# A change to a kernel

A Trainium2 kernel in Tile for eight cores. Each change is traced through the code before it is run; then its result is given, and at the end why.

## The inputs

From the reference program:

~~~python
D_MODEL = 1024
BATCH = 1
SEQ = 1024
DEPTH = 2
SSM_HEADS = 16
SSM_HEAD_DIM = 64
SSM_INNER = SSM_HEADS * SSM_HEAD_DIM
SSM_GROUPS = 2
SSM_STATE = 128
SSM_CONV = 5
SSM_CHUNK = 128
SSM_XBC = SSM_INNER + 2 * SSM_GROUPS * SSM_STATE
POOL_WIDTH = D_MODEL
POOL_WINDOWS = (2, 4, 8, 16)
POOL_GROUP = POOL_WIDTH // len(POOL_WINDOWS)
EVEN_IN = SSM_INNER + SSM_XBC + 2 * SSM_HEADS + POOL_WIDTH
EVEN_MIX = SSM_INNER + POOL_WIDTH
ATT_HEADS = 8
ATT_HEAD_DIM = 64
ATT_BLOCK = 128
REL_BUCKETS = 32
REL_MAX_DIST = 128
FF = 2816
FF_CONV = 3
EPS = 1e-6
N_EVEN = (DEPTH + 1) // 2
N_ODD = DEPTH // 2
kernel_name = 'hybrid_ssd_pool_diffattn_encoder'
~~~

The reference program's inputs, by name, type and shape, before any split over the cores:

~~~text
x: bfloat16 [1, 1024, 1024]
c: bfloat16 [1, 1024]
norm_g: bfloat16 [2, 4, 1024]
w_ada: bfloat16 [2, 1024, 6144]
b_ada: bfloat16 [2, 6144]
e_w_in: bfloat16 [1, 1024, 3616]
e_conv_w: bfloat16 [1, 5, 1536]
e_conv_b: bfloat16 [1, 1536]
e_dt_bias: bfloat16 [1, 2, 16]
e_a_log: bfloat16 [1, 2, 16]
e_d_skip: bfloat16 [1, 16]
e_ssm_norm: bfloat16 [1, 1024]
e_pool_w: bfloat16 [1, 4, 256, 256]
e_pool_scale: bfloat16 [1, 1024]
e_w_out: bfloat16 [1, 2048, 1024]
o_w_qkv: bfloat16 [1, 1024, 3072]
o_lam_q1: bfloat16 [1, 64]
o_lam_k1: bfloat16 [1, 64]
o_lam_q2: bfloat16 [1, 64]
o_lam_k2: bfloat16 [1, 64]
o_subln: bfloat16 [1, 128]
o_w_o: bfloat16 [1, 1024, 1024]
rel_table: bfloat16 [32, 8]
f_w_up: bfloat16 [2, 1024, 5632]
f_conv_w: bfloat16 [2, 3, 2816]
f_conv_b: bfloat16 [2, 2816]
f_w_down: bfloat16 [2, 2816, 1024]
~~~

## The kernel

This version passes the check below. Parts that the changes do not touch are left out, as marked.

~~~python
import math
import ml_dtypes
import numpy as np
import concourse.bass as bass
from concourse import mybir
BF = mybir.dt.bfloat16
F32 = mybir.dt.float32
A = mybir.AluOpType
AF = mybir.ActivationFunctionType
AX = mybir.AxisListType
G8 = [list(range(8))]
P = 128
KC = 8
W0, W1, W2 = 132, 130, 128
UW = 148
FFT = 22
EPS = 1e-6
NRING = 6
LAM_INIT = 0.8 - 0.6 * math.exp(-0.3 * 1)
def input_shard_spec():
    return {}
def _bucket(rel):
    n = np.abs(rel)
    nf = np.maximum(n, 1).astype(np.float32)
    large = 8 + (np.log(nf / np.float32(8)) / np.float32(math.log(16)) * np.float32(8)).astype(np.int32)
    large = np.minimum(large, 15)
    return (rel > 0) * 16 + np.where(n < 8, n, large)
def _const_tables():
    b16 = ml_dtypes.bfloat16
    i = np.arange(P)
    t, s = i[:, None], i[None, :]
    mats = [t == s, t + s == P - 1, t > s, t < s, t <= s, t >= s, np.ones((P, P))]
    cm = np.concatenate([m.astype(np.float32) for m in mats], axis=1).astype(b16)
    rel = np.arange(512) - 255
    onehot = np.zeros((32, 512), np.float32)
    onehot[_bucket(rel), np.arange(512)] = 1.0
    qt = np.arange(8)[:, None]
    kt = (np.arange(1024) // P)[None, :]
    far = np.concatenate([kt > qt + 1, kt < qt - 1, ], axis=1).astype(np.float32)
    qhot = (qt == kt).astype(np.float32)
    far = np.concatenate([far, qhot], axis=1)
    inv = np.ones((8, 4, W0), np.float32)
    for r in range(8):
        pos = r * P - 2 + np.arange(W0)
        for g, w in enumerate((2, 4, 8, 16)):
            cnt = np.clip(pos - w // 2 + w, 0, 1024) - np.clip(pos - w // 2, 0, 1024)
            inv[r, g] = 1.0 / np.maximum(cnt, 1)
    edge = np.ones((8, 4), np.float32)
    edge[0, 0] = 0.0
    edge[7, 1] = 0.0
    edge[0::4, 2] = 0.0
    edge[3::4, 3] = 0.0
    return cm, onehot.astype(b16), far.astype(b16), inv.reshape(8, 4 * W0), edge
def kernel(tc, ins, outs, dbg=None):
    nc = tc.nc
    V, S, T, Q, SY = nc.vector, nc.scalar, nc.tensor, nc.gpsimd, nc.sync
    out = outs[0]
    pid = nc.partition_id()
    grp = pid // 4
    qtr = pid % 4
    cm_np, oh_np, far_np, inv_np, edge_np = _const_tables()
    cm_d = nc.inline_tensor(cm_np, name="cm_table")
    oh_d = nc.inline_tensor(oh_np, name="onehot_table")
    far_d = nc.inline_tensor(far_np, name="far_table")
    inv_d = nc.inline_tensor(inv_np, name="invcnt_table")
    edge_d = nc.inline_tensor(edge_np, name="edge_table")
    frow_d = nc.dram_tensor("frow_scratch", [1, 512], BF, kind="Internal")
    def D(name, ap):
        if dbg is not None:
            dbg(nc, name, ap)
    with (
        tc.sbuf_pool(name="cst", bufs=1) as cp,
        tc.sbuf_pool(name="wgt", bufs=1) as wp,
        tc.sbuf_pool(name="ring", bufs=NRING) as rp,
        tc.sbuf_pool(name="act", bufs=1) as ap_,
        tc.sbuf_pool(name="tmp", bufs=2) as tp,
        tc.psum_pool(name="ps", bufs=4) as pp,
        tc.psum_pool(name="pb", bufs=2) as pb,
    ):
        def bank(dt=F32):
            n = 512 if dt == F32 else 1024
            return pp.tile([P, n], dt, name="bank")
        def big():
            return pb.tile([P, 1024], F32, name="big")
        def hold(dma, first):
            tc.add_manual_dep(dma.ins, first.ins.name, mybir.DependencyInfo(mybir.DependencyClass.Sync, mybir.DependencyReason.DATA), reason="queue order")
        def act_set(name):
            tc.keep_in_program_order(S.preload_act_table_set(name))
        SILU, LNEXP = "silu_and_others", "natural_log_exp_and_others"
        act_set(SILU)
        v0r = cp.tile([P, P], BF, name="v0r")
        V.memset(v0r[:], 0.0)
        ba = ins["b_ada"][:, :]
        SY.dma_start(out=v0r[0:8, :], in_=ins["c"][0, :].rearrange("(r p) -> r p", p=P))
        SY.dma_start(out=v0r[8:10, :], in_=ba[0, bass.ds(pid * 256, 256)].rearrange("(r p) -> r p", p=P))
        SY.dma_start(out=v0r[10:18, :], in_=ins["norm_g"][0, 0, :].rearrange("(r p) -> r p", p=P))
        cm = cp.tile([P, 7 * P], BF, name="cm")
        SY.dma_start(out=cm[:, 0:256], in_=cm_d[:, 0:256])
        ident, jflip = cm[:, 0:128], cm[:, 128:256]
        MF, MB = cm[:, 256:384], cm[:, 384:512]
        RF, RB = cm[:, 512:640], cm[:, 640:768]
        ones = cm[:, 768:896]
        wad = ins["w_ada"]
        wA = ap_.tile([P, KC, 256], BF, name="wA", tag="s4a")
        SY.dma_start(out=wA[:], in_=wad[0, :, bass.ds(pid * 256, 256)].rearrange("(k p) n -> p k n", p=P))
        xtb = ap_.tile([P, 8, 1024], BF, name="xtb", tag="bigB")
        xt = [xtb[:, i, :] for i in range(8)]
        for i in range(8):
            SY.dma_start(out=xt[i], in_=ins["x"][0, P * i:P * i + P, :])
        win_ = ins["e_w_in"]
        wsm = wp.tile([P, KC, 5, P], BF, name="wsm", tag="wsm")
        wb = [wsm[:, :, i, :] for i in range(5)]
        wdt = wp.tile([P, KC, 4], BF, name="wdt")
        def win_load(dst, off, n):
            return SY.dma_start(out=dst, in_=win_[0, :, bass.ds(off, n)].rearrange("(k p) n -> p k n", p=P))
        epsc = cp.tile([P, 1], F32, name="epsc")
        V.memset(epsc[:], EPS)
        def tvec(rows, name):
            ps = bank(BF)
            T.transpose(ps[:, 0:P], rows[:], ident)
            t = cp.tile([P, P], F32, name=name)
            V.tensor_copy(t[:], ps[:, 0:P])
            return t
        v0 = tvec(v0r, "v0")
        cs = cp.tile([P, 8], BF, name="cs")
        S.activation(cs[:], v0[:, 0:8], AF.Silu)
        act_set(LNEXP)
        def ada(wt, nch, bias, dst):
            ps = bank()
            for q in range(nch):
                for k in range(KC):
                    T.matmul(ps[:, q:q + 1], wt[:, k, P * q:P * q + P], cs[:, k:k + 1], start=k == 0, stop=k == KC - 1)
            return V.tensor_tensor(dst, ps[:, 0:nch], bias, A.add)
        def bcast_all(dst, src, pat):
            with tc.collective(replica_groups=G8, shared_outs=[dst], sems=1) as cc:
                (rv,) = cc.sems
                n = cc.remote_dma_broadcast_einops(dst, src, remote_sem=rv, repeat=pat)
                cc.wait_inc(rv, n, acquire=[dst])
        def a2a(dst, src):
            with tc.collective(replica_groups=G8, shared_outs=[dst], sems=1) as cc:
                (rv,) = cc.sems
                n = cc.remote_dma_broadcast_einops(dst, src, remote_sem=rv, rearrange="R p S f -> S p R f")
                cc.wait_inc(rv, n, acquire=[dst])
        def windows(t, w):
            a = t[:]
            return bass.AP(a.tensor, a.offset, [a.ap[0], [P, 8], [1, w]])
        mAs = cp.tile([P, 2], F32, name="mAs")
        mod_a = ada(wA, 2, v0[:, 8:10], mAs[:])
        mA = cp.tile([P, 8, 2], F32, name="mA")
        bcast_all(mA[:], mAs[:], "R p f -> S p R f")
        mAv = mA[:].rearrange("p a b -> p (a b)")
        v3r = cp.tile([P, P], BF, name="v3r")
        V.memset(v3r[:], 0.0)
        smr = cp.tile([1, 8], BF, name="smr")
        def later(out, in_, q=SY):
            d = q.dma_start(out=out, in_=in_)
            hold(d, mod_a)
            return d
        edge = cp.tile([P, 4], F32, name="edge")
        hold(win_load(wb[2], grp * P + 2048, P), mod_a)
# ... lines 161 to 181 left out
        v1r = cp.tile([P, P], BF, name="v1r")
# ... lines 183 to 187 left out
        invc = cp.tile([P, 4, W0], F32, name="invc")
        later(invc[:].rearrange("p a b -> p (a b)"), inv_d[bass.ds(pid, 1), :].broadcast_to([P, 4 * W0]))
        plw = wp.tile([P, 4, 2, 256], BF, name="plw")
        for g in range(4):
            later(plw[:, g], ins["e_pool_w"][0, g].rearrange("(k p) n -> p k n", p=P))
        dsk = cp.tile([P, 1], BF, name="dsk")
        for h in range(2):
            later(dsk[64 * h:64 * h + 64, :], ins["e_d_skip"][:, bass.ds(pid * 2 + h, 1)].broadcast_to([64, 1]))
        lamr = cp.tile([1, 4, 64], BF, name="lamr")
        for j, nm in enumerate(("o_lam_q1", "o_lam_k1", "o_lam_q2", "o_lam_k2")):
            later(lamr[:, j, :], ins[nm][:, :])
        xo = ap_.tile([P, 1024], BF, name="xo", tag="ypad")
        later(xo[:], ins["x"][0, bass.ds(pid * P, P), :])
        xh = ap_.tile([4, 1024], BF, name="xh", tag="btk")
        later(xh[0:2, :], ins["x"][0, bass.ds((pid * P + 1022) % 1024, 2), :])
        later(xh[2:4, :], ins["x"][0, bass.ds((pid * P + P) % 1024, 2), :])
        v2r = cp.tile([P, P], BF, name="v2r")
        fcw = ins["f_conv_w"][:, :, :].rearrange("l w (r p) -> (l w r) p", p=P)
        later(v2r[:], fcw[0:128, :])
        relc = cp.tile([32, 1], BF, name="relc")
        later(relc[:], ins["rel_table"][:, bass.ds(pid, 1)])
        oneh = cp.tile([32, 512], BF, name="oneh")
        later(oneh[:], oh_d[:, :])
        stream = []
        def ring_src(shape, parts):
            stream.append((shape, parts))
            return len(stream) - 1
# ... lines 215 to 220 left out
        def ff_stream(l):
            wu = ins["f_w_up"][l].rearrange("(k p) n -> p k n", p=P)
            wd = ins["f_w_down"][l].rearrange("(j p) n -> p j n", p=P)
            up = [ring_src([2, KC, 256], [(m, wu[:, :, 2816 * m + 256 * b:2816 * m + 256 * b + 256]) for m in range(2)]) for b in range(11)]
            dn = [ring_src([min(4, FFT - 4 * b), 1024], [(slice(None), wd[:, 4 * b:min(4 * b + 4, FFT), :])]) for b in range(6)]
            return up, dn
# ... lines 227 to 231 left out
        def ring_done(n, first=None, upto=NRING):
            while len(loaded) < min(n + upto, len(stream)):
                shape, parts = stream[len(loaded)]
                raw = rp.tile([P, 4096], BF, name="rg")
                a, b = shape[0], int(np.prod(shape[1:]))
                v = raw[:, 0:a * b].rearrange("p (a b) -> p a b", a=a)
                if len(shape) == 3:
                    v = v.rearrange("p a (k n) -> p a k n", k=shape[1])
                for sl, src in parts:
                    d = SY.dma_start(out=v[:, sl], in_=src)
                    if first is not None:
                        hold(d, first)
                loaded.append(v)
        ssq = cp.tile([P, 8], F32, name="ssq")
        rst = cp.tile([P, 8], F32, name="rst")
        dgx = ap_.tile([P, 8, P], BF, name="dgx", tag="hnorm")
        hm = ap_.tile([P, KC, 1028], BF, name="hm", tag="bigA")
        Q.memset(hm[:, :, 0:2], 0.0)
        Q.memset(hm[:, :, 1026:1028], 0.0)
        for hf in range(2):
            c4 = slice(4 * hf, 4 * hf + 4)
            for i in range(4 * hf, 4 * hf + 4):
                sq = tp.tile([P, 1024], BF, name="sqx", tag="t2k", bufs=6)
# ... lines 255 to 262 left out
            lnv = tp.tile([P, 4], F32, name="lnv")
# ... lines 264 to 276 left out
        gs_a = cp.tile([P, 8], F32, name="gs_a")
        V.scalar_tensor_tensor(gs_a[:], mAv[:, 8:16], 1.0, v0[:, 10:18], A.add, A.mult)
        shb = cp.tile([P, 8], BF, name="shb")
        V.tensor_copy(shb[:], mAv[:, 0:8])
        bin_ = cp.tile([P, 5], F32, name="bin_")
        dtb = cp.tile([P, 4], F32, name="dtb")
        def fold(b):
            ps = bank()
            for k in range(KC):
                T.matmul(ps[:, 0:1], wb[b][:, k, :], shb[:, k:k + 1], start=k == 0, stop=k == KC - 1)
            V.tensor_copy(bin_[:, b:b + 1], ps[:, 0:1])
            for k in range(KC):
                (V if b in (3, 2) else Q).tensor_scalar(wb[b][:, k, :], wb[b][:, k, :], gs_a[:, k:k + 1], 1.0, A.mult, A.mult)
        def fold_dt():
            ps = bank()
            T.matmul(ps[:, 0:4], ones[0:1, :], smr[:, 0:4], start=True, stop=False)
            for k in range(KC):
                T.matmul(ps[:, 0:4], shb[:, k:k + 1].broadcast_to([P, P]), wdt[:, k, :], start=False, stop=k == KC - 1)
            V.tensor_copy(dtb[:], ps[:, 0:4])
            V.tensor_tensor(wdt[:], wdt[:], gs_a[:].unsqueeze(2).broadcast_to([P, KC, 4]), A.mult)
        upad = ap_.tile([P, 1044], BF, name="upad")
        Q.memset(upad[:, 0:10], 0.0)
        Q.memset(upad[:, 1034:1044], 0.0)
        preb = ap_.tile([P, 3, 1028], BF, name="preb", tag="pre")
        pre = [preb[:, i, :] for i in range(3)]
        post = [ap_.tile([P, 1024], BF, name=f"post{i}") for i in range(3)]
# ... lines 303 to 306 left out
        zs = ap_.tile([P, 1024], BF, name="zs", tag="zs")
        def project(b, hf):
            ps = bank()
            for k in range(KC):
                T.matmul(ps[:], wb[b][:, k, :], hm[:, k, 2 + 512 * hf:514 + 512 * hf], start=k == 0, stop=k == KC - 1)
            return ps
        def project_pre(b):
            for hf in range(2):
                ps = project(b, hf)
                V.tensor_scalar(pre[b - 1][:, 2 + 512 * hf:514 + 512 * hf], ps[:], bin_[:, b:b + 1], None, A.add)
        def conv(i):
            for hf in range(2):
                ps = bank()
                for w in range(5):
                    T.matmul(ps[:], cdg[:, 5 * i + w, :], pre[i][:, 512 * hf + w:512 * hf + w + 512], start=w == 0, stop=w == 4)
                S.activation(post[i][:, 512 * hf:512 * hf + 512], ps[:], AF.Silu, bias=v3[:, 35 + i:36 + i])
        fold(2)
        fold(3)
        v3 = tvec(v3r, "v3")
        cdg = ap_.tile([P, 15, P], BF, name="cdg", tag="xa")
        for i in range(15):
            V.tensor_scalar(cdg[:, i, :], ident, v3[:, 20 + i:21 + i], None, A.mult)
        preq = ap_.tile([P, 2, 260], BF, name="preq", tag="og")
        for n in range(2):
            ps = bank()
            for k in range(KC):
                T.matmul(ps[:, 0:260], wb[2 + n][:, k, :], hm[:, k, bass.ds(qtr * 256, 260)], start=k == 0, stop=k == KC - 1)
            V.tensor_scalar(preq[:, n, :], ps[:, 0:260], bin_[:, 2 + n:3 + n], None, A.add)
        fold(4)
        fold(1)
        fold(0)
        V.tensor_scalar(preq[:, :, 0:2], preq[:, :, 0:2], edge[:, 2:3], None, A.mult)
        V.tensor_scalar(preq[:, :, 258:260], preq[:, :, 258:260], edge[:, 3:4], None, A.mult)
        act_set(SILU)
        bcq = ap_.tile([P, 2, 256], BF, name="bcq", tag="sq_o")
        ps = bank()
        for n in range(2):
            for w in range(5):
                T.matmul(ps[:, 256 * n:256 * n + 256], cdg[:, 5 + 5 * n + w, :], preq[:, n, w:w + 256], start=w == 0, stop=w == 4)
            bc_op = S.activation(bcq[:, n, :], ps[:, 256 * n:256 * n + 256], AF.Silu, bias=v3[:, 36 + n:37 + n])
        act_set(LNEXP)
        bcall = ap_.tile([P, 8, 2, 256], BF, name="bcall", tag="acts")
        bcast_all(bcall[:].rearrange("p r n t -> p r (n t)"), bcq[:].rearrange("p n t -> p (n t)"), "R p f -> S p R f")
        ring_done(0, first=bc_op, upto=3)
        fold_dt()
        ps = bank()
# ... lines 353 to 356 left out
        dtv = cp.tile([P, 2, 8, 2], F32, name="dtv")
        dta = cp.tile([P, 32], F32, name="dta")
        dtm = cp.tile([P, 32], F32, name="dtm")
        dtr = cp.tile([P, 2, 8, 2], F32, name="dtr")
        dtf = dtv[:].rearrange("p d c h -> p (d c h)")
        V.tensor_tensor(dtr[:], dtp, dtb[:].rearrange("p (d h) -> p d h", d=2).unsqueeze(2).broadcast_to([P, 2, 8, 2]), A.add)
        dtrf = dtr[:].rearrange("p d c h -> p (d c h)")
        alp = bank()
        T.matmul(alp[:, 0:4], ones[0:1, :], smr[:, 4:8], start=True, stop=True)
        negA = cp.tile([P, 4], F32, name="negA")
        S.activation(negA[:], alp[:, 0:4], AF.Exp)
        V.tensor_scalar(dtm[:], dtrf, 0.0, None, A.max)
        V.scalar_tensor_tensor(dta[:], dtm[:], -2.0, dtrf, A.mult, A.add)
        S.activation(dta[:], dta[:], AF.Exp)
        S.activation(dta[:], dta[:], AF.Ln, bias=1.0)
        V.tensor_tensor(dtf, dtm[:], dta[:], A.add)
        abf = cp.tile([P, 2, 8, 2], BF, name="abf")
        for d in range(2):
            V.scalar_tensor_tensor(abf[:, d], dtv[:, d], -1.0, negA[:, 2 * d:2 * d + 2].unsqueeze(1).broadcast_to([P, 8, 2]), A.mult, A.mult)
        D("dt", dtf)
        av = [abf[:, d].rearrange("p c h -> p (c h)") for d in range(2)]
        for hf in range(2):
            ps = project(4, hf)
            u_op = V.tensor_scalar(upad[:, 10 + 512 * hf:522 + 512 * hf], ps[:], bin_[:, 4:5], None, A.add)
        ually = ap_.tile([P, 8, UW], BF, name="ually")
        a2a(ually[:], windows(upad, UW))
        ring_done(0, first=u_op)
        RE = ap_.tile([P, 2, 2, 16, P], BF, name="RE", tag="bigB")
        Rm, Ec = RE[:, 0], RE[:, 1]
        Q.tensor_tensor(Rm[:, 1], RB.unsqueeze(1).broadcast_to([P, 16, P]), av[1].unsqueeze(2).broadcast_to([P, 16, P]), A.mult)
        V.tensor_tensor(Rm[:, 0], RF.unsqueeze(1).broadcast_to([P, 16, P]), av[0].unsqueeze(2).broadcast_to([P, 16, P]), A.mult)
        dcp = bank()
        for d in range(2):
            T.matmul(dcp[:, 16 * d:16 * d + 16], (MF, MB)[d], av[d], start=True, stop=True)
        T.matmul(dcp[:, 32:64], ones, abf[:].rearrange("p d c h -> p (d c h)"), start=True, stop=True)
        dec = cp.tile([P, 64], F32, name="dec")
        S.activation(dec[:], dcp[:, 0:64], AF.Exp)
        cdec = dec[:, 32:64].rearrange("p (d c h) -> p d c h", d=2, c=8)
        dtd = cp.tile([P, 32], F32, name="dtd")
        V.tensor_tensor(dtd[:], dtf, dec[:, 0:32], A.mult)
        Es = ap_.tile([P, 16, P], BF, name="Es", tag="s4a")
        for d in range(2):
            for q in range(4):
                ps = bank()
                T.matmul(ps[:], ones, Rm[:, d, 4 * q:4 * q + 4, :], start=True, stop=True)
                S.activation(Ec[:, d, 4 * q:4 * q + 4, :].rearrange("p a b -> p (a b)"), ps[:], AF.Exp)
        for q in range(4):
            ps = bank()
            T.matmul(ps[:], MF, Rm[:, 0, 4 * q:4 * q + 4, :], start=True, stop=False)
            T.matmul(ps[:], MB, Rm[:, 1, 4 * q:4 * q + 4, :], start=False, stop=True)
            S.activation(Es[:, 4 * q:4 * q + 4, :].rearrange("p a b -> p (a b)"), ps[:], AF.Exp)
        project_pre(1)
        for n in range(2):
            V.tensor_copy(post[1 + n][:].rearrange("p (q t) -> p q t", q=4), bcall[:, bass.ds(grp * 4, 4), n, :])
        bps = bank(BF)
        for c in range(8):
            T.transpose(bps[:, P * c:P * c + P], Bt[:, P * c:P * c + P], ident)
        btk = ap_.tile([P, 8, P], BF, name="btk", tag="btk")
        S.copy(btk[:].rearrange("p a b -> p (a b)"), bps[:])
        CBm = ap_.tile([P, 2, 8, P], BF, name="CBm", tag="CBm")
        for q in range(2):
            ps = bank()
            for c in range(4):
                cc = 4 * q + c
                T.matmul(ps[:, P * c:P * c + P], Bt[:, P * cc:P * cc + P], Ct[:, P * cc:P * cc + P], start=True, stop=True)
            for d in range(2):
                V.tensor_tensor(CBm[:, d, 4 * q:4 * q + 4, :], ps[:].rearrange("p (a b) -> p a b", b=P), (RF, RB)[d].unsqueeze(1).broadcast_to([P, 4, P]), A.mult)
        Mm, Cs = RE[:, 0], RE[:, 1]
        for d in range(2):
            V.tensor_tensor(Mm[:, d].rearrange("p (c h) l -> p c h l", h=2), Es[:].rearrange("p (c h) l -> p c h l", h=2), CBm[:, d].unsqueeze(2).broadcast_to([P, 8, 2, P]), A.mult)
            V.tensor_tensor(Cs[:, d].rearrange("p (c h) l -> p c h l", h=2), Ec[:, d].rearrange("p (c h) l -> p c h l", h=2), Ct[:].rearrange("p (c l) -> p c l", l=P).unsqueeze(2).broadcast_to([P, 8, 2, P]), A.mult)
        act_set(SILU)
        conv(0)
# ... lines 430 to 432 left out
        for c in range(8):
            T.transpose(xps[:, P * c:P * c + P], xc[:, P * c:P * c + P], ident)
        xb3 = ap_.tile([P, 3, 16, 64], BF, name="xb3", tag="pre")
        xtk = xb3[:, 0]
        S.copy(xtk.rearrange("p a b -> p (a b)"), xps[:])
        xsd = xb3[:, 1:3]
        xdt = ap_.tile([P, 2, 16, 64], BF, name="xdt", tag="xdt")
        for d in range(2):
            V.tensor_tensor(xsd[:, d], xps[:].rearrange("p (a b) -> p a b", b=64), dtd[:, 16 * d:16 * d + 16].unsqueeze(2).broadcast_to([P, 16, 64]), A.mult)
        for d in range(2):
            Q.tensor_tensor(xdt[:, d], xtk, dtf[:, 16 * d:16 * d + 16].unsqueeze(2).broadcast_to([P, 16, 64]), A.mult)
        for hf in range(2):
            ps = project(0, hf)
            S.activation(zs[:, 512 * hf:512 * hf + 512], ps[:], AF.Silu, bias=bin_[:, 0:1])
        act_set(LNEXP)
        D("zs", zs[:])
        st = []
        for c4 in range(2):
            ps = big()
            for cc in range(4):
                c = 4 * c4 + cc
                T.matmul(ps[:, 256 * cc:256 * cc + 256], btk[:, c, :], xsd[:, :, 2 * c:2 * c + 2, :].rearrange("p d h x -> p d (h x)"), start=True, stop=True)
            st.append(ps[:].rearrange("p (a d h x) -> p a d h x", a=4, d=2, h=2))
        sin = ap_.tile([P, 2, 8, 2, 64], BF, name="sin", tag="sin")
        def stv(c, d, h):
            return st[c // 4][:, c % 4, d, h, :]
        for step in range(7):
            for d in range(2):
                src_c = step if d == 0 else 7 - step
                dst_c = src_c + 1 if d == 0 else src_c - 1
                if step == 0:
                    S.copy(sin[:, d, dst_c], st[src_c // 4][:, src_c % 4, d])
                    continue
                for h in range(2):
                    V.scalar_tensor_tensor(sin[:, d, dst_c, h, :], sin[:, d, src_c, h, :], cdec[:, d, src_c, h:h + 1], stv(src_c, d, h), A.mult, A.add)
        pg = ap_.tile([P, 8, W0], BF, name="pg", tag="hnorm")
        for g in range(4):
            u = ually[:, 2 * g:2 * g + 2, :]
            cur, ln, wd = u, UW, 1
            while wd < 2 ** (g + 1):
                ln -= wd
                nt = tp.tile([P, 2, UW], F32, name="psum_w", tag="t1k", bufs=4)
                V.tensor_tensor(nt[:, :, 0:ln], cur[:, :, 0:ln], cur[:, :, wd:wd + ln], A.add)
                cur, wd = nt, 2 * wd
            o = 8 - wd // 2
            mt = tp.tile([P, 2, W0], F32, name="pmean", tag="t1k", bufs=4)
            V.tensor_tensor(mt[:], cur[:, :, o:o + W0], invc[:, g, :].unsqueeze(1).broadcast_to([P, 2, W0]), A.mult)
            V.tensor_tensor(pg[:, 2 * g:2 * g + 2, :], mt[:], u[:, :, 8:8 + W0], A.subtract)
        v1 = tvec(v1r, "v1")
        v2 = tvec(v2r, "v2")
        def gvec(l, n):
            return v1[:, 32 * l + 8 * n:32 * l + 8 * n + 8]
        def scaled_gain(scale, g, name):
            t = cp.tile([P, 8], F32, name=name)
            V.scalar_tensor_tensor(t[:], scale, 1.0, g, A.add, A.mult)
            return t
        mB = cp.tile([P, 8, 4], F32, name="mB")
        mC = cp.tile([P, 8, 6], F32, name="mC")
        mBC = cp.tile([P, 8, 10], F32, name="mBC")
        mBCs = cp.tile([P, 10], F32, name="mBCs")
        ada(loaded[i_wB], 4, v3[:, 10:14], mBCs[:, 0:4])
        for q in range(2):
            ada(loaded[i_wC[q]], 3, v3[:, 14 + 3 * q:17 + 3 * q], mBCs[:, 4 + 3 * q:7 + 3 * q])
        ring_done(3)
        bcast_all(mBC[:], mBCs[:], "R p f -> S p R f")
        V.tensor_copy(mB[:], mBC[:, :, 0:4])
        V.tensor_copy(mC[:], mBC[:, :, 4:10])
        mBv = mB[:].rearrange("p a b -> p (a b)")
        mCv = mC[:].rearrange("p a b -> p (a b)")
        def prod(a, b, name):
            t = cp.tile([P, 8], F32, name=name)
            V.tensor_tensor(t[:], a, b, A.mult)
            return t
        gg = [prod(mBv[:, 0:8], gvec(0, 1), "gg0"), prod(mBv[:, 24:32], gvec(0, 3), "gg1"),
              prod(mCv[:, 16:24], gvec(1, 1), "gg2"), prod(mCv[:, 40:48], gvec(1, 3), "gg3")]
        gs = [None, scaled_gain(mBv[:, 16:24], gvec(0, 2), "gs1"), scaled_gain(mCv[:, 8:16], gvec(1, 0), "gs2"),
              scaled_gain(mCv[:, 32:40], gvec(1, 2), "gs3")]
        sh = [None, mBv[:, 8:16], mCv[:, 0:8], mCv[:, 24:32]]
        xT = ap_.tile([P, KC, W0], F32, name="xT", tag="xb")
        for kp in range(2):
            ps = bank(BF)
            psv = ps[:, 0:4 * 140].rearrange("p (a b) -> p a b", b=140)
            for kk in range(4):
                k = 4 * kp + kk
                T.transpose(psv[:, kk, 2:130], xo[:, P * k:P * k + P], ident)
                T.transpose(psv[:, kk, 132:136], xh[:, P * k:P * k + P], ident[0:4, 0:4])
            ks = slice(4 * kp, 4 * kp + 4)
            V.tensor_copy(xT[:, ks, 2:130], psv[:, :, 2:130])
            V.tensor_copy(xT[:, ks, 0:2], psv[:, :, 132:134])
            V.tensor_copy(xT[:, ks, 130:132], psv[:, :, 134:136])
        xTb = ap_.tile([P, KC, W0], BF, name="xTb", tag="xnb", bufs=2)
        S.copy(xTb[:], xT[:])
        ypad = ap_.tile([P, 1028], BF, name="ypad", tag="ypad")
        Q.memset(ypad[:, 0:2], 0.0)
        Q.memset(ypad[:, 1026:1028], 0.0)
        for hf in range(2):
            yp = bank()
            for c4 in range(4):
                c = 4 * hf + c4
                for h in range(2):
                    o = yp[64 * h:64 * h + 64, P * c4:P * c4 + P]
                    mm = [(xdt[:, d, 2 * c + h, :], Mm[:, d, 2 * c + h, :]) for d in range(2)]
                    if c > 0:
                        mm.append((sin[:, 0, c, h, :], Cs[:, 0, 2 * c + h, :]))
                    if c < 7:
                        mm.append((sin[:, 1, c, h, :], Cs[:, 1, 2 * c + h, :]))
                    for n, (l, r) in enumerate(mm):
                        T.matmul(o, l, r, start=n == 0, stop=n == len(mm) - 1)
            yt = tp.tile([P, 512], BF, name="yt", tag="t1k", bufs=4)
            V.scalar_tensor_tensor(yt[:], xc[:, 512 * hf:512 * hf + 512], dsk[:, 0:1], yp[:], A.mult, A.add)
            gate_op = V.tensor_tensor(ypad[:, 2 + 512 * hf:514 + 512 * hf], yt[:], zs[:, 512 * hf:512 * hf + 512], A.mult)
        D("ypad", ypad[:])
        yall = ap_.tile([P, 8, W0], BF, name="yall", tag="yall")
        a2a(yall[:], windows(ypad, W0))
        def accum():
            acc = [big(), big()]
            def at_(d, w):
                b = 512 * ((d % 4) // 2) + W0 * (d % 2)
                return acc[d // 4][:, b:b + w]
            def pair(d0, w):
                b = 512 * ((d0 % 4) // 2)
                return acc[d0 // 4][:, b:b + 2 * W0].rearrange("p (a b) -> p a b", a=2)[:, :, 0:w]
            return at_, pair
        lp = cp.tile([1, 2, 64], F32, name="lp")
        hold(V.tensor_tensor(lp[:], lamr[:, 0::2, :], lamr[:, 1::2, :], A.mult), gate_op)
        ls = cp.tile([1, 2], F32, name="ls")
        V.tensor_reduce(ls[:], lp[:], axis=AX.X, op=A.add)
        S.activation(ls[:], ls[:], AF.Exp)
        for j in range(8):
            wj = loaded[i_wout[j // 4]][:, j % 4, :]
            Q.tensor_scalar(wj, wj, v1[:, 64 + j:65 + j], 1.0, A.mult, A.mult)
        ypt = ap_.tile([P, 8, W0], BF, name="ypt")
        for g in range(4):
            ps = bank()
            for dt_ in range(2):
                for ct in range(2):
                    T.matmul(ps[:, W0 * dt_:W0 * dt_ + W0], plw[:, g, ct, P * dt_:P * dt_ + P], pg[:, 2 * g + ct, :], start=ct == 0, stop=ct == 1)
                S.activation(ypt[:, 2 * g + dt_, :], ps[:, W0 * dt_:W0 * dt_ + W0], AF.Identity, scale=v1[:, 72 + 2 * g + dt_:73 + 2 * g + dt_])
        acc_at, acc_pair = accum()
        for d in range(8):
            for j in range(8):
                T.matmul(acc_at(d, W0), loaded[i_wout[2 + j // 4]][:, j % 4, P * d:P * d + P], ypt[:, j, :], start=j == 0 and d % 2 == 0, stop=j == 7, skip_group_check=True)
        ring_done(5)
        def rms_bc(sq, w, name, dt=BF, n=1024):
            ps = bank()
            for k in range(KC):
                T.matmul(ps[:, 0:w], ones, sq[:, k, :], start=k == 0, stop=k == KC - 1)
            l = tp.tile([P, w], F32, name="lnr")
            S.activation(l[:], ps[:, 0:w], AF.Ln, bias=epsc[:, 0:1], scale=1.0 / n)
            r = tp.tile([P, w], dt, name=name)
            S.activation(r[:], l[:], AF.Exp, scale=-0.5)
            return r
        def bc8(r, w, n=8):
            return r.unsqueeze(1).broadcast_to([P, n, w])
        def residual(pair, w, ggv, xprev, xprevb, name, tag):
            sq = ap_.tile([P, 8, W0], BF, name="sq_o")
            og = ap_.tile([P, 8, W0], BF, name="og")
            for d0 in range(0, 8, 2):
                ps = pair(d0)
                S.activation(sq[:, d0:d0 + 2, 0:w], ps, AF.Square)
                V.tensor_tensor(og[:, d0:d0 + 2, 0:w], ps, ggv[:, d0:d0 + 2].unsqueeze(2).broadcast_to([P, 2, w]), A.mult)
            r = rms_bc(sq[:, :, 0:w], w, "rstd_o")
            xnb = ap_.tile([P, 8, W0], BF, name=name + "b", tag="xnb", bufs=2)
            for d0 in range(0, 8, 4):
                ds_ = slice(d0, d0 + 4)
                V.tensor_tensor(og[:, ds_, 0:w], og[:, ds_, 0:w], bc8(r[:], w, 4), A.mult)
                V.tensor_tensor(xnb[:, ds_, 0:w], og[:, ds_, 0:w], xprevb[:, ds_, 0:w], A.add)
            xn = ap_.tile([P, 8, w], F32, name=name, tag=tag)
            def finish():
                for d0 in range(0, 8, 4):
                    ds_ = slice(d0, d0 + 4)
                    V.tensor_tensor(xn[:, ds_, :], og[:, ds_, 0:w], xprev[:, ds_, 0:w], A.add)
            return xn, xnb, finish
        def norm_mod(x, w, gsv, shv, name):
            sq = ap_.tile([P, 8, W0], BF, name="sq_n", tag="sq_n")
# ... lines 608 to 610 left out
            h = ap_.tile([P, 8, w], BF, name=name, tag="hnorm")
            for d0 in range(0, 8, 2):
                ds_ = slice(d0, d0 + 2)
                t = tp.tile([P, 2, W0], BF, name="nm_t")
# ... lines 615 to 618 left out
        def fcw_col(l, w, j):
            n = 66 * l + 22 * w + j
            return v2[:, n:n + 1] if n < 128 else v3[:, 39 + n - 128:40 + n - 128]
        def ffn_up(l, h, wi, up, acts):
# ... lines 623 to 627 left out
            for b in range(11):
# ... lines 629 to 636 left out
                cv = tp.tile([P, 2, wo_], F32, name="cv", tag="t1k", bufs=4)
                for jj in range(2):
# ... lines 639 to 641 left out
                    S.activation(cv[:, jj, :], pg_[:, g0:g0 + wo_], AF.Identity, bias=v1[:, bcol:bcol + 1], scale=fcw_col(l, 0, j))
                    V.scalar_tensor_tensor(cv[:, jj, :], pg_[:, g0 + 1:g0 + 1 + wo_], fcw_col(l, 1, j), cv[:, jj, :], A.mult, A.add)
                    V.scalar_tensor_tensor(cv[:, jj, :], pg_[:, g0 + 2:g0 + 2 + wo_], fcw_col(l, 2, j), cv[:, jj, :], A.mult, A.add)
                sl = tp.tile([P, 2, wo_], BF, name="sl", tag="th", bufs=3)
                S.activation(sl[:], cv[:], AF.Silu)
                ring_done(up[b] + 1)
                V.tensor_tensor(acts[:, 2 * b:2 * b + 2, 0:wo_], pv[:, 0:2 * wo_].rearrange("p (a b) -> p a b", a=2), sl[:], A.mult)
            act_set(LNEXP)
        sqy = ap_.tile([P, 8, W0], BF, name="sqy", tag="sq_n")
# ... lines 651 to 653 left out
        def out_pair(d0):
            for d in (d0, d0 + 1):
                for j in range(8):
                    T.matmul(acc_at(d, W0), loaded[i_wout[j // 4]][:, j % 4, P * d:P * d + P], yall[:, j, :], start=False, stop=j == 7, skip_group_check=True)
            return acc_pair(d0, W0)
        x1, x1b, fin1 = residual(out_pair, W0, gg[0], xT, xTb, "x1", "xa")
        ring_done(i_ff0[0][0])
        hf0 = norm_mod(x1b, W0, gs[1], sh[1], "hf0")
        fin1()
        D("x1", x1[:])
        acts = ap_.tile([P, FFT, W1], BF, name="acts", tag="acts")
        ffn_up(0, hf0, W0, i_ff0[0], acts)
        dn_at, dn_pair = accum()
        for jb in range(5):
            for d in range(8):
                for j in range(4 * jb, 4 * jb + 4):
                    T.matmul(dn_at(d, W1), loaded[i_ff0[1][jb]][:, j % 4, P * d:P * d + P], acts[:, j, :], start=j == 0 and d % 2 == 0, stop=j % 4 == 3, skip_group_check=True)
            ring_done(i_ff0[1][jb] + 1)
        def dn0_pair(d0):
            for d in (d0, d0 + 1):
                for j in range(20, FFT):
                    T.matmul(dn_at(d, W1), loaded[i_ff0[1][5]][:, j % 4, P * d:P * d + P], acts[:, j, :], start=False, stop=j == FFT - 1, skip_group_check=True)
            return dn_pair(d0, W1)
        x2, x2b, fin2 = residual(dn0_pair, W1, gg[1], x1[:, :, 1:131], x1b[:, :, 1:131], "x2", "xb")
        ring_done(i_wo[0])
        hq = norm_mod(x2b[:, :, 1:129], W2, gs[2], sh[2], "hq")
        fin2()
        D("x2", x2[:])
        wqkv = wp.tile([P, KC, 3, P], BF, name="wqkv", tag="wsm")
# ... lines 683 to 686 left out
        frow = cp.tile([1, 512], BF, name="frow")
        V.tensor_copy(frow[:], fps[0:1, :])
        Q.dma_start(out=frow_d[:, :], in_=frow[:])
        nbr = cp.tile([P, 384], BF, name="nbr")
        fa = frow_d[0:1, 0:1]
        Q.dma_start(out=nbr[:], in_=bass.AP(fa.tensor, fa.offset, [[1, P], [1, 384]]))
        nl = cp.tile([1, 1], F32, name="nl")
        V.scalar_tensor_tensor(nl[:], ls[:, 1:2], -LAM_INIT, ls[:, 0:1], A.add, A.subtract)
        onef = cp.tile([1, P], F32, name="onef")
        V.memset(onef[:], 1.0)
        nps = bank()
        T.matmul(nps[:, 0:1], onef[:], nl[:], start=True, stop=True)
        nlam = cp.tile([P, 1], F32, name="nlam")
        V.tensor_copy(nlam[:], nps[:, 0:1])
        hall = ap_.tile([P, 8, KC, P], BF, name="hall", tag="bigA")
        bcast_all(hall[:].rearrange("p r k t -> p r (k t)"), hq[:].rearrange("p k t -> p (k t)"), "R p f -> S p R f")
        qab = ap_.tile([P, 2, 1024], BF, name="qab", tag="xdt")
        kab = ap_.tile([P, 2, 1024], BF, name="kab", tag="s4a")
        qa = [qab[:, m, :] for m in range(2)]
        ka = [kab[:, m, :] for m in range(2)]
        fart = ap_.tile([P, 3072], BF, name="fart", tag="pre")
        Q.dma_start(out=fart[64:72, :], in_=far_d[:, :])
        cfar = cp.tile([P, 2], BF, name="cfar")
        Q.dma_start(out=cfar[64:72, 0:1], in_=ins["rel_table"][31:32, bass.ds(pid, 1)].broadcast_to([8, 1]))
        Q.dma_start(out=cfar[64:72, 1:2], in_=ins["rel_table"][15:16, bass.ds(pid, 1)].broadcast_to([8, 1]))
        V.tensor_scalar(fart[64:72, 0:1024], fart[64:72, 0:1024], cfar[64:72, 0:1], None, A.mult)
        for m in range(2):
            V.scalar_tensor_tensor(ka[m][64:72, :], fart[64:72, 1024:2048], cfar[64:72, 1:2], fart[64:72, 0:1024], A.mult, A.add)
            V.tensor_copy(qa[m][64:72, :], fart[64:72, 2048:3072])
        for j, dst in ((0, qa), (1, ka)):
            for hf in range(2):
                ps = bank()
                for k in range(KC):
                    T.matmul(ps[:].rearrange("p (a b) -> p a b", b=P), wqkv[:, k, j, :], hall[:, 4 * hf:4 * hf + 4, k, :], start=k == 0, stop=k == KC - 1)
                sc = 0.125 if j == 0 else 1.0
                cs_ = slice(512 * hf, 512 * hf + 512)
                V.tensor_scalar(dst[0][0:64, cs_], ps[0:64, :], sc, None, A.mult)
                S.activation(dst[1][0:64, cs_], ps[64:128, :], AF.Copy, scale=sc)
        vv = ap_.tile([P, 8, P], BF, name="vv", tag="zs")
        for hf in range(2):
            ps = bank()
            for c4 in range(4):
                for k in range(KC):
                    T.matmul(ps[:, P * c4:P * c4 + P], hall[:, 4 * hf + c4, k, :], wqkv[:, k, 2, :], start=k == 0, stop=k == KC - 1)
            S.copy(vv[:, 4 * hf:4 * hf + 4, :].rearrange("p a b -> p (a b)"), ps[:])
        opad = ap_.tile([P, 1026], BF, name="opad", tag="ypad")
        Q.memset(opad[:, 0:1], 0.0)
        Q.memset(opad[:, 1025:1026], 0.0)
        oraw = ap_.tile([P, 8, P], F32, name="oraw", tag="sin")
        oss = cp.tile([P, 8], F32, name="oss")
        for i in range(8):
            pr, dg = [], []
            for m in range(2):
                s = big()
                lo, hi = max(0, P * (i - 1)), min(1024, P * (i + 2))
                for hf in range(2):
                    a, b = max(lo, 512 * hf), min(hi, 512 * hf + 512)
                    near = a < b
                    T.matmul(s[:, 512 * hf:512 * hf + 512], qa[m][0:72, P * i:P * i + P], ka[m][0:72, 512 * hf:512 * hf + 512], start=True, stop=True)
                    if near:
                        nb0 = a - P * (i - 1)
                        T.matmul(s[:, a:b], jflip, nbr[:, nb0:nb0 + b - a], start=False, stop=True, skip_group_check=True)
                mx = tp.tile([P, 1], F32, name=f"mx{m}")
                V.tensor_reduce(mx[:], s[:], axis=AX.X, op=A.max, negate=True)
                p = tp.tile([P, 1024], BF, name=f"p{m}", tag="t2k", bufs=6)
                sm = tp.tile([P, 1], F32, name=f"sm{m}")
                S.activation(p[:], s[:], AF.Exp, bias=mx[:, 0:1], accum_out=sm[:, 0:1])
                rc = tp.tile([P, 1], F32, name=f"rc{m}")
                V.reciprocal(rc[:], sm[:])
                d_ = tp.tile([P, P], BF, name=f"dg{m}")
                if m == 0:
                    V.tensor_scalar(d_[:], ident, rc[:, 0:1], None, A.mult)
                else:
                    V.tensor_scalar(d_[:], ident, rc[:, 0:1], nlam[:, 0:1], A.mult, A.mult)
                pr.append(p)
                dg.append(d_)
            at = tp.tile([P, 8, P], BF, name="at", tag="t2k", bufs=6)
            for q in range(2):
# ... lines 765 to 769 left out
                if q == 0:
                    V.tensor_copy(at[:, 0:4, :].rearrange("p a b -> p (a b)"), ps[:])
                else:
                    S.copy(at[:, 4:8, :].rearrange("p a b -> p (a b)"), ps[:])
            ps = bank()
            for kt in range(8):
                T.matmul(ps[:, 0:P], at[:, kt, :], vv[:, kt, :], start=kt == 0, stop=kt == 7)
            junk = tp.tile([P, P], BF, name="junk", tag="th", bufs=3)
            S.activation(junk[:], ps[:, 0:P], AF.Square, accum_out=oss[:, i:i + 1])
            V.tensor_copy(oraw[:, i, :], ps[:, 0:P])
        orn = cp.tile([P, 8], F32, name="orn")
        S.activation(orn[:], oss[:], AF.Ln, bias=epsc[:, 0:1], scale=1.0 / P)
        S.activation(orn[:], orn[:], AF.Exp, scale=-0.5)
        onb = ap_.tile([P, 8, P], BF, name="onb", tag="btk")
        for i in range(8):
            V.tensor_scalar(onb[:, i, :], oraw[:, i, :], orn[:, i:i + 1], None, A.mult)
        ps = bank(BF)
        for i in range(8):
# ... lines 788 to 790 left out
        oall = ap_.tile([P, 8, W1], BF, name="oall", tag="yall")
        a2a(oall[:], windows(opad, W1))
        def wo_pair(d0):
            ps = bank()
            for d in (d0, d0 + 1):
                for j in range(8):
                    T.matmul(ps[:, W0 * (d - d0):W0 * (d - d0) + W1], loaded[i_wo[j // 4]][:, j % 4, P * d:P * d + P], oall[:, j, :], start=j == 0, stop=j == 7)
            return ps[:, 0:2 * W0].rearrange("p (a b) -> p a b", a=2)[:, :, 0:W1]
# ... lines 799 to 803 left out
        identf = cp.tile([P, P], F32, name="identf")
        V.tensor_copy(identf[:], ident)
        onesf = cp.tile([P, P], F32, name="onesf")
        V.memset(onesf[:], 1.0)
        x3t = ap_.tile([P, 1024], F32, name="x3t", tag="CBm")
        ggr = ap_.tile([P, 1024], F32, name="ggr", tag="xdt")
        for q in range(2):
# ... lines 811 to 815 left out
            for d4 in range(4):
                dgg = tp.tile([P, P], F32, name="dgg", tag="th", bufs=3)
# ... lines 818 to 820 left out
        acts = ap_.tile([P, FFT, W1], BF, name="acts1", tag="acts")
# ... lines 822 to 829 left out
        fss = cp.tile([P, 2], F32, name="fss")
        yg = ap_.tile([P, 1024], F32, name="yg", tag="sin")
        for q in range(2):
            junk2 = tp.tile([P, 512], BF, name="junk2", tag="t1k", bufs=4)
            S.activation(junk2[:], yf[:, 512 * q:512 * q + 512], AF.Square, accum_out=fss[:, q:q + 1])
            V.tensor_tensor(yg[:, 512 * q:512 * q + 512], yf[:, 512 * q:512 * q + 512], ggr[:, 512 * q:512 * q + 512], A.mult)
        frs = cp.tile([P, 1], F32, name="frs")
# ... lines 837 to 839 left out
        ob = ap_.tile([P, 1024], BF, name="ob", tag="zs")
        oevery = ap_.tile([P, 8, 1024], BF, name="oevery", tag="bigB")
        V.scalar_tensor_tensor(ob[:], yg[:], frs[:, 0:1], x3t[:], A.mult, A.add)
        bcast_all(oevery[:], ob[:], "R p f -> S p R f")
        SY.dma_start(out=out[0].rearrange("(r p) d -> p r d", p=P), in_=oevery[:])
~~~

## The check

Each version is built for the chip and then run in the instruction-level simulator with its race detector on. The run must end, and the outputs must be finite and agree with the reference within bounds. A version can fail by a data race, a semaphore race, a deadlock, NaN or inf, wrong values, a read of memory that it has not written, or a refusal by the build. The simulator fills memory that was never written with NaN and refuses most reads of bytes that still belong to an earlier tile. Tile gives a tile its slot at its first write; tiles of one tag take their slots in the order in which the code first writes them, while other ready work may be reordered; a deadlock over slots is found when the kernel is built. The race detector takes semaphore waits and drains, with what follows from them, as order. Queue order serves between TensorE's matmuls and transposes, except in the row-tile case below; on another engine it does not order a compute instruction's write after an earlier compute instruction's read, whatever the distance. It also counts as data races, when nothing orders them, two engines on one PSUM bank and 32-partition quadrant, reads included; two matmuls from different row tiles of one tiling mode into one bank and quadrant; and two Pool instructions in which different Q7 cores both read or both write the same 16 partitions, the cores being counted from each operand's start partition. A wait on an engine's compute instruction covers its earlier compute instructions. Most reads of SBUF or PSUM bytes last written under another tensor's name are refused, padding included.

## Change 1, to the kernel above

~~~diff
--- before.py
+++ after.py
@@ -51,9 +51,31 @@
     edge[0::4, 2] = 0.0
     edge[3::4, 3] = 0.0
     return cm, onehot.astype(b16), far.astype(b16), inv.reshape(8, 4 * W0), edge
+class ActQueue:
+    def __init__(self, tc):
+        self.tc, self.s = tc, tc.nc.scalar
+        self.cur, self.since = None, []
+    def __getattr__(self, n):
+        return getattr(self.s, n)
+    def _order(self, later, first):
+        self.tc.add_manual_dep(later.ins, first.ins.name, mybir.DependencyInfo(mybir.DependencyClass.NoSync, mybir.DependencyReason.DATA), reason="table order")
+    def activation(self, out, in_, func, **kw):
+        r = self.s.activation(out, in_, func, **kw)
+        if func in (AF.Exp, AF.Ln, AF.Silu):
+            if self.cur is not None:
+                self._order(r, self.cur)
+            self.since.append(r)
+        return r
+    def table(self, name):
+        p = self.s.preload_act_table_set(name)
+        for r in self.since:
+            self._order(p, r)
+        if self.cur is not None:
+            self._order(p, self.cur)
+        self.cur, self.since = p, []
 def kernel(tc, ins, outs, dbg=None):
     nc = tc.nc
-    V, S, T, Q, SY = nc.vector, nc.scalar, nc.tensor, nc.gpsimd, nc.sync
+    V, S, T, Q, SY = nc.vector, ActQueue(tc), nc.tensor, nc.gpsimd, nc.sync
     out = outs[0]
     pid = nc.partition_id()
     grp = pid // 4
@@ -85,7 +107,7 @@
         def hold(dma, first):
             tc.add_manual_dep(dma.ins, first.ins.name, mybir.DependencyInfo(mybir.DependencyClass.Sync, mybir.DependencyReason.DATA), reason="queue order")
         def act_set(name):
-            tc.keep_in_program_order(S.preload_act_table_set(name))
+            S.table(name)
         SILU, LNEXP = "silu_and_others", "natural_log_exp_and_others"
         act_set(SILU)
         v0r = cp.tile([P, P], BF, name="v0r")
@@ -380,7 +402,6 @@
             u_op = V.tensor_scalar(upad[:, 10 + 512 * hf:522 + 512 * hf], ps[:], bin_[:, 4:5], None, A.add)
         ually = ap_.tile([P, 8, UW], BF, name="ually")
         a2a(ually[:], windows(upad, UW))
-        ring_done(0, first=u_op)
         RE = ap_.tile([P, 2, 2, 16, P], BF, name="RE", tag="bigB")
         Rm, Ec = RE[:, 0], RE[:, 1]
         Q.tensor_tensor(Rm[:, 1], RB.unsqueeze(1).broadcast_to([P, 16, P]), av[1].unsqueeze(2).broadcast_to([P, 16, P]), A.mult)
@@ -405,6 +426,36 @@
             T.matmul(ps[:], MF, Rm[:, 0, 4 * q:4 * q + 4, :], start=True, stop=False)
             T.matmul(ps[:], MB, Rm[:, 1, 4 * q:4 * q + 4, :], start=False, stop=True)
             S.activation(Es[:, 4 * q:4 * q + 4, :].rearrange("p a b -> p (a b)"), ps[:], AF.Exp)
+        pg = ap_.tile([P, 8, W0], BF, name="pg", tag="hnorm")
+        pool_first = None
+        for g in range(4):
+            u = ually[:, 2 * g:2 * g + 2, :]
+            cur, ln, wd = u, UW, 1
+            while wd < 2 ** (g + 1):
+                ln -= wd
+                nt = tp.tile([P, 2, UW], F32, name="psum_w", tag="pq", bufs=3)
+                pool_op = Q.tensor_tensor(nt[:, :, 0:ln], cur[:, :, 0:ln], cur[:, :, wd:wd + ln], A.add)
+                pool_first = pool_op if pool_first is None else pool_first
+                cur, wd = nt, 2 * wd
+            o = 8 - wd // 2
+            mt = tp.tile([P, 2, W0], F32, name="pmean", tag="pq", bufs=3)
+            Q.tensor_tensor(mt[:], cur[:, :, o:o + W0], invc[:, g, :].unsqueeze(1).broadcast_to([P, 2, W0]), A.mult)
+            Q.tensor_tensor(pg[:, 2 * g:2 * g + 2, :], mt[:], u[:, :, 8:8 + W0], A.subtract)
+        ring_done(0, first=pool_first)
+        xT = ap_.tile([P, KC, W0], F32, name="xT", tag="xb")
+        for kp in range(2):
+            ps = bank(BF)
+            psv = ps[:, 0:4 * 140].rearrange("p (a b) -> p a b", b=140)
+            for kk in range(4):
+                k = 4 * kp + kk
+                T.transpose(psv[:, kk, 2:130], xo[:, P * k:P * k + P], ident)
+                T.transpose(psv[:, kk, 132:136], xh[:, P * k:P * k + P], ident[0:4, 0:4])
+            ks = slice(4 * kp, 4 * kp + 4)
+            V.tensor_copy(xT[:, ks, 2:130], psv[:, :, 2:130])
+            V.tensor_copy(xT[:, ks, 0:2], psv[:, :, 132:134])
+            V.tensor_copy(xT[:, ks, 130:132], psv[:, :, 134:136])
+        xTb = ap_.tile([P, KC, W0], BF, name="xTb", tag="xnb", bufs=2)
+        S.copy(xTb[:], xT[:])
         project_pre(1)
         for n in range(2):
             V.tensor_copy(post[1 + n][:].rearrange("p (q t) -> p q t", q=4), bcall[:, bass.ds(grp * 4, 4), n, :])
@@ -465,19 +516,6 @@
                     continue
                 for h in range(2):
                     V.scalar_tensor_tensor(sin[:, d, dst_c, h, :], sin[:, d, src_c, h, :], cdec[:, d, src_c, h:h + 1], stv(src_c, d, h), A.mult, A.add)
-        pg = ap_.tile([P, 8, W0], BF, name="pg", tag="hnorm")
-        for g in range(4):
-            u = ually[:, 2 * g:2 * g + 2, :]
-            cur, ln, wd = u, UW, 1
-            while wd < 2 ** (g + 1):
-                ln -= wd
-                nt = tp.tile([P, 2, UW], F32, name="psum_w", tag="t1k", bufs=4)
-                V.tensor_tensor(nt[:, :, 0:ln], cur[:, :, 0:ln], cur[:, :, wd:wd + ln], A.add)
-                cur, wd = nt, 2 * wd
-            o = 8 - wd // 2
-            mt = tp.tile([P, 2, W0], F32, name="pmean", tag="t1k", bufs=4)
-            V.tensor_tensor(mt[:], cur[:, :, o:o + W0], invc[:, g, :].unsqueeze(1).broadcast_to([P, 2, W0]), A.mult)
-            V.tensor_tensor(pg[:, 2 * g:2 * g + 2, :], mt[:], u[:, :, 8:8 + W0], A.subtract)
         v1 = tvec(v1r, "v1")
         v2 = tvec(v2r, "v2")
         def gvec(l, n):
@@ -508,20 +546,6 @@
         gs = [None, scaled_gain(mBv[:, 16:24], gvec(0, 2), "gs1"), scaled_gain(mCv[:, 8:16], gvec(1, 0), "gs2"),
               scaled_gain(mCv[:, 32:40], gvec(1, 2), "gs3")]
         sh = [None, mBv[:, 8:16], mCv[:, 0:8], mCv[:, 24:32]]
-        xT = ap_.tile([P, KC, W0], F32, name="xT", tag="xb")
-        for kp in range(2):
-            ps = bank(BF)
-            psv = ps[:, 0:4 * 140].rearrange("p (a b) -> p a b", b=140)
-            for kk in range(4):
-                k = 4 * kp + kk
-                T.transpose(psv[:, kk, 2:130], xo[:, P * k:P * k + P], ident)
-                T.transpose(psv[:, kk, 132:136], xh[:, P * k:P * k + P], ident[0:4, 0:4])
-            ks = slice(4 * kp, 4 * kp + 4)
-            V.tensor_copy(xT[:, ks, 2:130], psv[:, :, 2:130])
-            V.tensor_copy(xT[:, ks, 0:2], psv[:, :, 132:134])
-            V.tensor_copy(xT[:, ks, 130:132], psv[:, :, 134:136])
-        xTb = ap_.tile([P, KC, W0], BF, name="xTb", tag="xnb", bufs=2)
-        S.copy(xTb[:], xT[:])
         ypad = ap_.tile([P, 1028], BF, name="ypad", tag="ypad")
         Q.memset(ypad[:, 0:2], 0.0)
         Q.memset(ypad[:, 1026:1028], 0.0)
@@ -709,10 +733,11 @@
         cfar = cp.tile([P, 2], BF, name="cfar")
         Q.dma_start(out=cfar[64:72, 0:1], in_=ins["rel_table"][31:32, bass.ds(pid, 1)].broadcast_to([8, 1]))
         Q.dma_start(out=cfar[64:72, 1:2], in_=ins["rel_table"][15:16, bass.ds(pid, 1)].broadcast_to([8, 1]))
-        V.tensor_scalar(fart[64:72, 0:1024], fart[64:72, 0:1024], cfar[64:72, 0:1], None, A.mult)
+        Q.tensor_scalar(fart[64:72, 0:1024], fart[64:72, 0:1024], cfar[64:72, 0:1], 1.0, A.mult, A.mult)
+        Q.tensor_scalar(fart[64:72, 1024:2048], fart[64:72, 1024:2048], cfar[64:72, 1:2], 1.0, A.mult, A.mult)
         for m in range(2):
-            V.scalar_tensor_tensor(ka[m][64:72, :], fart[64:72, 1024:2048], cfar[64:72, 1:2], fart[64:72, 0:1024], A.mult, A.add)
-            V.tensor_copy(qa[m][64:72, :], fart[64:72, 2048:3072])
+            Q.tensor_tensor(ka[m][64:72, :], fart[64:72, 1024:2048], fart[64:72, 0:1024], A.add)
+            Q.tensor_copy(qa[m][64:72, :], fart[64:72, 2048:3072])
         for j, dst in ((0, qa), (1, ka)):
             for hf in range(2):
                 ps = bank()
~~~

### Trace

1. Hunks in order.
 - `ActQueue` is added. It wraps `nc.scalar`, records Exp, Ln and Silu activations, and ties them to table preloads with NoSync edges.
 - `S` becomes `ActQueue(tc)`.
 - `act_set` calls `S.table(name)` and drops `tc.keep_in_program_order`.
 - `ring_done(0, first=u_op)` is removed from after the `ually` exchange.
 - The `pg` block moves ahead of `project_pre(1)`, from V to Q, with new tag `pq`, bufs=3. `ring_done(0, first=pool_first)` follows it.
 - The `xT`/`xTb` block moves up too (tags `xb`, `xnb`, two banks). The old copies of both blocks are deleted.
 - The `fart`, `ka` and `qa` rows 64:72 move from V to Q, with one extra in-place multiply on `fart[64:72, 1024:2048]`.

2. `ActQueue`: can an activation run under the wrong table? The first `table(SILU)` has `cur` None and `since` empty. The `cs` Silu is ordered after it. `table(LNEXP)` is then ordered after that Silu and after the SILU preload. In the middle, the `Es` and `Ec` Exps precede `act_set(SILU)`, and `conv(0)` and `zs` come after it. At the end, `act_set(LNEXP)` after the eleven FFN trips collects every Silu. The edge direction matches `hold`: the dependent instruction first, then the name of the one it depends on. Both ends are on ScalarE, which the Trainium skill gives as strict FIFO, so issue order is enough for the table in force. Identity and Copy are untracked, but the skill lists both as filler in every set; Square is untracked as well, and the skill does not place it by name. Calls pass `out, in_, func` positionally, so the signature fits; `S.copy` reaches the engine through `__getattr__`. The printed calls keep their table.

3. `ring_done` moved: is a `loaded` entry read before it exists? `ring_done(0, first=bc_op, upto=3)` fills entries 0 to 2, and the moved call fills 3 to 5. The first printed read is `loaded[i_wB]` in `ada`, after both. Those loads now wait for the first Q add, which waits for `ually`, which waits for every core's `upad`. No printed `upad` writer needs entries 3 to 5, so no cycle forms.

4. Pool-window block, slots of `pq`. For g=0 there is one `psum_w` (ln 147) and one `pmean`. For g=2 there are three `psum_w` (ln 147, 145, 141), then `pmean`. For g=3 there are four: 147, 145, 141, 133; `wd` ends at 16, `o` = 0, and `cur[:, :, 0:132]` lies inside 133. Each tile reads only its predecessor, so at most two are live against three slots. Reads stay within written columns: at g=0, `wd`=2, `o`=7 and 7+132=139, within 147. All operands are SBUF, legal for GpSimd, and all start at partition 0, so core k always handles partitions 16k to 16k+15. Semaphores between dependent adds come from Tile's tracking. `pg` takes `hnorm` after `dgx`, as before.

5. Space. `pq` adds 3 × 2×148×4 = 3552 bytes, before padding, while `t1k` shrinks because its 1184-byte user left. The whole total cannot be formed, since allocations in the omitted lines are unseen. Growth is about 3 KiB.

6. `xT` moved: who writes its sources? `xo` and `xh` come from `later` DMAs, issued well before. `xh` has tag `btk`; the `btk` tile is now written after `xh` is read in code order, which shortens the wait on that slot. `xo` shares `ypad`, whose next owner still follows. Columns 2:130 and 132:136 of each 140-wide group are written and only those are read. Bank tiles are released by the V copies. Nothing fails here.

7. Attention rows on Q: are the values right? `fart[64:72, 0:1024]` holds 0/1 flags times the `cfar` entry, exact in bf16, as is the second product. The flags `kt > qt + 1` and `kt < qt - 1` are disjoint, so the sum has at most one nonzero term. `qa` rows are plain copies. The bytes of `fart` and `cfar` are DMA-written first, under those names. Values hold.

8. Same rows: which Q7 cores touch them? Every operand begins at partition 64 and spans 8. Counting cores from the operand's start partition, core 0 reads and writes partitions 64 to 71. Every other printed Pool compute instruction begins at partition 0 and spans all 128, so there core 4 handles 64 to 79. The passing kernel placed only DMAs of Q at 64:72, with the arithmetic on V; the class is new. The check counts two unordered Pool instructions in which different cores read, or write, the same 16 partitions.

9. Is there an order with the neighbours? Next in code on Q:
 `Q.memset(opad[:, 0:1], 0.0)`
 Here core 4 writes partitions 64 to 79. Just before stands `Q.tensor_copy(qa[m][64:72, :], ...)`, where core 0 writes 64 to 71. The memset's slot waits come from `ypad`: the sends of `a2a(yall[:], ...)`, finished much earlier and not downstream of the `qa` copy. It shares no bytes with `qab`, `kab` or `fart`, so dependency tracking gives no edge. The Trainium skill states that consecutive Pool instructions are not a barrier between Q7 cores. If the scheduler puts the memset first, the `fart` multiplies wait on DMAs of `fart` and `cfar`; a DMA issued after the memset in the queue does not prove the memset complete.

10. Could a later wait on Q separate them? The readers of `qa` and `ka` are TensorE matmuls feeding `s`; those wait on Q, but Q does not wait back before `opad`. The `opad` data arrive in omitted lines after the score loop, and `a2a(oall)` follows, both after the memsets. On the earlier side, the `wj` multiplies (core 4 on 64 to 79, reads and writes) precede the `fart` multiplies; the slot and data waits of the latter, the `pre` slot and three DMAs, do not follow from `wj` either. Two places therefore lack an order.

11. Weighing. Tables, ring loads, window slots, `xT` sources and values hold on the printed lines. The pair from step 9 has different cores writing partitions 64 to 79 with no wait between, in either schedule order; the `wj` pair is a second instance. Builder waits beyond byte tracking are unseen, which leaves some room for a pass. The forecast is a data race reported on the Pool instructions around the rows 64:72.

Verdict before the run: it fails with a data race (chance of passing: 19 in 100).

### Result

The version passed the check.

## Why change 1 passed

A near version was refused by the build:

~~~text
ValueError: I-2198: Engine Pool is invalid for TensorScalarPtr instruction. Must be DVE. A scalar_tensor_tensor runs only on the Vector engine (DVE), and the compiler refuses the program. Use nc.vector.scalar_tensor_tensor
~~~

From that version to this one:

~~~diff
--- before.py
+++ after.py
@@ -735,6 +735,7 @@
         Q.dma_start(out=cfar[64:72, 1:2], in_=ins["rel_table"][15:16, bass.ds(pid, 1)].broadcast_to([8, 1]))
         Q.tensor_scalar(fart[64:72, 0:1024], fart[64:72, 0:1024], cfar[64:72, 0:1], 1.0, A.mult, A.mult)
+        Q.tensor_scalar(fart[64:72, 1024:2048], fart[64:72, 1024:2048], cfar[64:72, 1:2], 1.0, A.mult, A.mult)
         for m in range(2):
-            Q.scalar_tensor_tensor(ka[m][64:72, :], fart[64:72, 1024:2048], cfar[64:72, 1:2], fart[64:72, 0:1024], A.mult, A.add)
+            Q.tensor_tensor(ka[m][64:72, :], fart[64:72, 1024:2048], fart[64:72, 0:1024], A.add)
             Q.tensor_copy(qa[m][64:72, :], fart[64:72, 2048:3072])
         for j, dst in ((0, qa), (1, ka)):
~~~

The place that could most easily have broken is the arithmetic on rows 64:72, moved from V to Q in hunk 7. The near version kept `Q.scalar_tensor_tensor(ka[m][64:72, :], ...)` and the build refused it: by the message, that instruction "runs only on the Vector engine (DVE)".

The passing version splits the work. `Q.tensor_scalar(fart[64:72, 1024:2048], ..., cfar[64:72, 1:2], 1.0, A.mult, A.mult)` multiplies first, then `Q.tensor_tensor(ka[m][64:72, :], ..., A.add)` adds. The first form already runs on Q in `fold` and on `wj`; the Trainium skill describes a `TENSOR_TENSOR` add on GpSimd. All operands are SBUF, so the ban on PSUM is not met.

The split is exact. The flags are 0 or 1, so each product is a `cfar` value or zero, and `kt > qt + 1` and `kt < qt - 1` cannot both hold, so the sum has at most one nonzero term. The extra product runs once, before the `m` loop; inside it, the second trip would scale by `cfar` twice.

The race detector reported no pair on these rows. The printed lines do not show which wait orders them against `Q.memset(opad[:, 0:1], 0.0)`; the schedule is not printed. The hazard of two cores on 16 partitions is real on trn2, and the check counts it; the pass says only that the detector found no such pair in the built schedule.

The trace in hindsight. Step 9 is right that the memset shares no bytes with these rows, so byte tracking gives no direct edge. The false step is step 10's "Two places therefore lack an order", repeated in step 11: it assumed that no other wait on the Pool queue, and no wait covering earlier Pool instructions, lay between. So the race does not follow in "either schedule order", as step 11 has it; the built schedule had no reported pair. What ordered the `opad` memset remains unproved from the printed code.

Step 10's second pair was also claimed too fast. `wj` is read by the matmuls of `out_pair`, whose results lead through `x1`, `x2` and `hq`; V and TensorE therefore wait on it. `Q.dma_start(out=frow_d[:, :], in_=frow[:])` waits for a V copy, which in code follows those V instructions; if the built schedule keeps that order, the wait covers them before the `fart` multiplies.

Step 7 checked values but never asked whether each operation is allowed on Pool. That was the real edge here: the removed line was a `scalar_tensor_tensor`, and every printed one in the passing kernel is on V. Step 8's core count is right.

To carry over. When arithmetic moves from VectorE to GpSimd, check each instruction kind for that engine first, splitting a fused `scalar_tensor_tensor`. Then follow waits through other engines before calling two Pool instructions on partly shared partitions unordered.
